# A change to a kernel

A Trainium2 kernel in raw Bass. Each change is traced through the code before it is run; then its result is given, and at the end why.

## The inputs

From the reference program:

~~~python
D_MODEL = 1024
BATCH = 1
SEQ = 256
DEPTH = 1
DEC_BATCH = 1
DEC_SEQ = 1024
PAST_LEN = 128
MIX_WIDTH = D_MODEL
ATTN_WIDTH = MIX_WIDTH // 2
FOURIER_WIDTH = MIX_WIDTH - ATTN_WIDTH
N_ATTN_HEADS = 4
ATTN_HEAD_V = ATTN_WIDTH // N_ATTN_HEADS
ATTN_HEAD_QK = ATTN_HEAD_V // 2
N_FOURIER_GROUPS = 4
FOURIER_GROUP = FOURIER_WIDTH // N_FOURIER_GROUPS
IN_PROJ_WIDTH = 3 * ATTN_WIDTH + FOURIER_WIDTH
Q_BLOCK = 128
PEER_HEADS = 8
PEER_N_KEYS = 128
PEER_N_EXPERTS = PEER_N_KEYS * PEER_N_KEYS
PEER_QUERY_DIM = 128
PEER_HALF = PEER_QUERY_DIM // 2
PEER_TOPK = 16
TOKEN_BLOCK = 128
LN_EPS = 1e-5
RMS_EPS = 1e-5
DEEPNORM_ALPHA = (2 * DEPTH) ** 0.25
DEEPNORM_BETA = (8 * DEPTH) ** -0.25
kernel_name = 'hybrid_diffattn_fnet_peer_encoder'
_drawn_inputs = setup_inputs
def setup_inputs(seed: int = 0) -> dict:
    key = jax.random.key(seed)
    ks = jax.random.split(key, 24)
    f32 = jnp.float32
    def nrm(k, shape, scale):
        return jax.random.normal(k, shape, f32) * scale
    col_scale = jnp.concatenate([jnp.ones((2 * ATTN_WIDTH,), f32),
                                 jnp.full((ATTN_WIDTH + FOURIER_WIDTH,), DEEPNORM_BETA, f32)])
    return {
        'x_prompt': nrm(ks[0], (BATCH, SEQ, D_MODEL), 1.0),
        'x_sample': nrm(ks[1], (DEC_BATCH, DEC_SEQ, D_MODEL), 1.0),
        'ln_in_g': 1.0 + nrm(ks[2], (D_MODEL,), 0.02),
        'ln_in_b': nrm(ks[3], (D_MODEL,), 0.02),
        'w_in': nrm(ks[4], (DEPTH, D_MODEL, IN_PROJ_WIDTH), D_MODEL ** -0.5) * col_scale,
        'lambda_q1': nrm(ks[5], (DEPTH, ATTN_HEAD_QK), 0.1),
        'lambda_k1': nrm(ks[6], (DEPTH, ATTN_HEAD_QK), 0.1),
        'lambda_q2': nrm(ks[7], (DEPTH, ATTN_HEAD_QK), 0.1),
        'lambda_k2': nrm(ks[8], (DEPTH, ATTN_HEAD_QK), 0.1),
        'subln_g': 1.0 + nrm(ks[9], (DEPTH, ATTN_HEAD_V), 0.02),
        'w_fourier': nrm(ks[10], (DEPTH, N_FOURIER_GROUPS, FOURIER_GROUP, FOURIER_GROUP),
                         FOURIER_GROUP ** -0.5 * DEEPNORM_BETA),
        'b_fourier': nrm(ks[11], (DEPTH, N_FOURIER_GROUPS, FOURIER_GROUP), 0.02),
        'w_out': nrm(ks[12], (DEPTH, MIX_WIDTH, D_MODEL), MIX_WIDTH ** -0.5 * DEEPNORM_BETA),
        'ln1_g': 1.0 + nrm(ks[13], (DEPTH, D_MODEL), 0.02),
        'ln1_b': nrm(ks[14], (DEPTH, D_MODEL), 0.02),
        'peer_wq': nrm(ks[15], (DEPTH, D_MODEL, PEER_HEADS * PEER_QUERY_DIM), D_MODEL ** -0.5),
        'peer_subkeys': nrm(ks[16], (DEPTH, PEER_HEADS, 2, PEER_N_KEYS, PEER_HALF), PEER_HALF ** -0.5),
        'peer_u': nrm(ks[17], (DEPTH, PEER_N_EXPERTS, D_MODEL), D_MODEL ** -0.5),
        'peer_v': nrm(ks[18], (DEPTH, PEER_N_EXPERTS, D_MODEL), DEEPNORM_BETA),
        'ln2_g': 1.0 + nrm(ks[19], (DEPTH, D_MODEL), 0.02),
        'ln2_b': nrm(ks[20], (DEPTH, D_MODEL), 0.02),
    }
def setup_inputs(seed=0):
    import zlib
    import numpy as np
    out = dict(_drawn_inputs(seed))
    spreads = {}
    factors = {}
    for name, (base, spread) in spreads.items():
        noise = np.random.default_rng([zlib.crc32(name.encode()), seed]).standard_normal(out[name].shape)
        drawn = base * np.exp(spread * noise) if base else spread * noise
        out[name] = __import__('jax').numpy.asarray(drawn.astype(out[name].dtype))
    for name, factor in factors.items():
        out[name] = (out[name] * factor).astype(out[name].dtype)
    return out
~~~

## The kernel

This version passes the check below. Parts that the changes do not touch are left out, as marked.

~~~python
from contextlib import ExitStack
import numpy as np
import concourse.bass as bass
from concourse import mybir
F32 = mybir.dt.float32
U32 = mybir.dt.uint32
F32R = mybir.dt.float32r
BF16 = mybir.dt.bfloat16
ALU = mybir.AluOpType
ACT = mybir.ActivationFunctionType
AX = mybir.AxisListType
P = 128
D = 1024
DC = D // P
S_PROMPT, S_SAMPLE = 256, 1024
NT = (S_PROMPT + S_SAMPLE) // P
T = NT * P
H = 4
HF = 4
DQK = 64
PH = 8
NK = 128
TOPK = 16
NSLOT = PH * TOPK
EPS = 1e-5
ALPHA = 2.0 ** 0.25
LAMBDA_INIT = 0.8 - 0.6
OUT_SCALE = 1.0 - LAMBDA_INIT
SLOPES = [2.0 ** (-8.0 * (h + 1) / H) for h in range(H)]
BATCHES = [(2, S_SAMPLE // P), (0, S_PROMPT // P)]
DIST_W = 2 * S_SAMPLE - P
RING = 8
NG = 4
ND = NT - NG
TD = ND * P
HN = TD // 2
NP = NK // 2
KP = NP // NG
SP_ = 2 * NSLOT // KP
GB_T = 4
NB = P // GB_T
SCORES_AT, LOAD_AT, EXP_AT = 16, 18, 26
HOT_G = 2
assert KP * NG == NP and SP_ * KP == 2 * NSLOT and 2 * HN == TD and SP_ % RING == 0
NEG = -3.0e38
DVE_ORDER = "1 v0 1 v1 5 g0 2 l0 2 u0 g1 a u1 1 a l1 1 a 1 a 1 a 1 a"
def token_blocks():
    return [(a, min(a + 512, T)) for a in range(0, T, 512)]
QUERY_BLOCKS = [(a, a + 2) for a in range(0, NT, 2)]
def build(nc, x, ln_g, ln_b, w_in, lq1, lk1, lq2, lk2, subln_g, w_f, b_f, w_out, ln1_g, ln1_b,
          wq, skt, pu, ut, pv, ln2_g, ln2_b, dft_sample, dft_prompt, dft_chan, gates, out):
    ctx = ExitStack()
    with ctx:
        origin = (nc.sbuf_base + 31) // 32 * 32
        def sb(name, at, cols, dt=F32):
            assert origin + 4 * (at + cols) <= nc.sbuf_usable_end
            return nc.alloc_sbuf_tensor_at(name, [P, cols], dt, offset=origin + 4 * at)
        def sem(name):
            return ctx.enter_context(nc.semaphore(name))
        BIG, XLN, QK, WB, GB, SM = 0, 20480, 30720, 40960, 49152, 51200
        big = sb("big", BIG, NT * 2 * D)
# ... lines 62 to 65 left out
        ident = sb("ident", SM, P)
# ... lines 67 to 98 left out
        def sm(cols):
            a = n_small[0]
            n_small[0] += cols
            assert n_small[0] <= 1200
            return small[:, a:a + cols]
# ... lines 104 to 109 left out
        gate = sm(NSLOT)
        iota_row = sm(P)
# ... lines 112 to 127 left out
        at = [0]
        def wk(cols):
            a = at[0]
            at[0] += cols
            assert at[0] <= NT * 2 * D - DC * T
            return big[:, DC * T + a:DC * T + a + cols]
# ... lines 134 to 137 left out
        idf = wk(PH * TOPK).bitcast(BF16)
        pabf = wk(NSLOT).bitcast(BF16).rearrange("p (c s) -> p c s", c=2)
        iab = wk(2 * NSLOT).rearrange("p (c s) -> p c s", c=2)
        eidf = wk(NSLOT)
        posu = wk(NSLOT).bitcast(U32).rearrange("p (h k) -> p h k", h=PH)
        pshift = wk(NSLOT).bitcast(U32)
        iu = wk(2 * PH * TOPK).bitcast(U32).rearrange("p (r k) -> p r k", r=2 * PH)
        hot = wk(16 * P).rearrange("p (w b n) -> p w b n", w=2, b=8)
        slot_t = wk(3 * P).rearrange("p (w t) -> p w t", w=3)
        idx = idx_sb[:, 0:NG * P].rearrange("p (t s) -> p t s", t=NG)
        idx_u = idx_sb[:, NG * P:]
        spread = [wbuf[:, :].rearrange("p (j t) -> p j t", j=NK), big[:, 0:8 * D].rearrange("p (j t) -> p j t", j=NK)]
        xh = xh_sb[:, :].rearrange("p (c t) -> p c t", c=DC)
        xl = xl_sb[:, :].rearrange("p (c t) -> p c t", c=DC)
        ah = ah_sb[:, :].rearrange("p (b e t) -> p b e t", b=2, e=2)
        al = al_sb[:, :].rearrange("p (b e t) -> p b e t", b=2, e=2)
        uh = uh_sb[:, :].rearrange("p (e c i) -> p e c i", e=2, c=DC)
        ul = ul_sb[:, :].rearrange("p (e c i) -> p e c i", e=2, c=DC)
        vh = vh_sb[:, :].rearrange("p (e d) -> p e d", e=2)
# ... lines 157 to 167 left out
        twin = [ctx.enter_context(nc.psum_tensor(f"twin{b}", [P, 1024], F32)) for b in range(4)]
        wide = twin[2:]
        act_psum = [t[:, :].rearrange("p (h n) -> p h n", h=2) for t in twin[:2]]
        def bank(n):
            return twin[n // 2][:, 512 * (n % 2):512 * (n % 2) + 512]
        def score_bank(t, c):
            return bank((6 if t <= NG + 1 else 2) + c % 2)
# ... lines 175 to 203 left out
        wq_mm, wq_ev = sem("wq_mm"), sem("wq_ev")
        sc_mm, sc_ev = sem("sc_mm"), sem("sc_ev")
        iota_done = sem("iota_done")
        sc_cur = sem("sc_cur")
        chain = sem("chain")
        scores_seen, slots_free = sem("scores_seen"), sem("slots_free")
        sc_used, best_sub, gate_exp = sem("sc_used"), sem("best_sub"), sem("gate_exp")
        retrieved = sem("retrieved")
        turn_mm, turn_ev = sem("turn_mm"), sem("turn_ev")
        hot_g, hot_v, hot_j = sem("hot_g"), sem("hot_v"), sem("hot_j")
        hot_dist = sem("hot_dist")
        g_mm, g_ev = sem("g_mm"), sem("g_ev")
        g_out = [sem(f"g_out{m}") for m in range(2)]
        xh_mm, xh_ev, xl_ev = sem("xh_mm"), sem("xh_ev"), sem("xl_ev")
        u_in = [sem(f"u_in{e}") for e in range(2)]
        v_in = [sem(f"v_in{e}") for e in range(2)]
        g_in = sem("g_in")
        uh_done, ul_done = sem("uh_done"), sem("ul_done")
        vh_done, vl_done = sem("vh_done"), sem("vl_done")
        h_mm, hid_done = sem("h_mm"), sem("hid_done")
# ... lines 224 to 233 left out
        USES = 2 * NSLOT // RING
        def use(t, s, v):
            return t * USES + (v * NSLOT + s) // RING + 1
        @block.sync
        def _(sp):
# ... lines 239 to 256 left out
            sp.dma_start(wf, w_f.rearrange("g c e -> c g e")).then_inc(four_in, 16)
            sp.dma_start(bf, b_f.rearrange("g e -> e g"), allow_slow_non_contiguous=True).then_inc(four_in, 16)
            for n in range(3):
                for k in range(2):
# ... lines 261 to 286 left out
            def store_gates(i, m):
                sp.wait_ge(g_ev, i * NB + (NB // 2 * (m + 1) + 4))
                sp.dma_start(g_by_i[:, :, bass.ds(i * P + 64 * m, 64)], spread[m]).then_inc(g_out[m], 16)
# ... lines 290 to 294 left out
            def load_u(c, e):
                sp.dma_start(raw[:, e, :], ut[bass.ds(c, 1), :, :].rearrange("a p n -> (a p) n"))\
                    .then_inc(u_in[e], 16)
            def load_gates(c):
                sp.wait_ge(gated, c + 1)
                sp.dma_start(g_in_sb, gates[bass.ds(c, 1), :, :].rearrange("a p n -> (a p) n")).then_inc(g_in, 16)
            def load_v(c, e):
                sp.dma_start(raw[:, e, :], v_by_j[bass.ds(c, 1), :, :].rearrange("a p n -> (a p) n"))\
                    .then_inc(v_in[e], 16)
# ... lines 304 to 334 left out
        def _(pool):
            pool.memset(ident[:, :], 0.0).then_inc(const_done, 1)
            pool.wait_ge(const_done, 1)
            pool.affine_select(out=ident[:, :], in_=ident[:, :], compare_op=ALU.not_equal, fill=1.0, base=0,
                               pattern=[[-1, P]], channel_multiplier=1).then_inc(const_done, 1)
            pool.wait_ge(dft_mm, 3 * 2 * HF)
            pool.iota(dist, pattern=[[-1, DIST_W]], base=S_SAMPLE - P, channel_multiplier=1,
                      allow_small_or_imprecise_dtypes=True).then_inc(iota_done, 1)
            pool.wait_ge(o_norm, NT)
            pool.wait_ge(ot_ev, NT)
            pool.iota(iota16, pattern=[[1, TOPK]], base=0, channel_multiplier=0,
                      allow_small_or_imprecise_dtypes=True).then_inc(iota_done, 1)
            pool.iota(iota_row, pattern=[[1, P]], base=0, channel_multiplier=0,
                      allow_small_or_imprecise_dtypes=True).then_inc(iota_done, 1)
            pool.wait_ge(iota_done, 3)
            with pool.Fori(0, ND) as i:
                pool.wait_ge(turn_ev, i + 1)
                for b in range(NB):
                    pool.wait_ge(g_mm, i * NB + b + 1)
                    pool.sem_inc(slots_free, 1)
                    for k in range(HOT_G):
                        t = GB_T * b + k
                        last = pool.tensor_scalar(hot[:, 0, 4 * (b % 2) + k, :], iota_row, slot_t[:, 0, t:t + 1],
                                                  slot_t[:, 2, t:t + 1], ALU.is_equal, ALU.mult)
                    last.then_inc(hot_g, 1)
            def tile(g, first, last):
                def copy_indices(dst, of, n):
                    pool.tensor_copy(dst, idx[:, bass.ds(of, 1), :].rearrange("p a s -> p (a s)"))\
                        .then_inc(idx_copied, 1)
                    pool.wait_ge(idx_copied, n)
                    pool.sem_inc(slots_free, 1)
                if first:
                    copy_indices(idx_u, 0, 1)
                for k in range(KP):
                    s = [k * SP_]
                    def gather(n):
                        for _ in range(n):
                            v, slot = divmod(s[0], NSLOT)
                            pool.wait_ge(row_used[s[0] % RING], use(g, slot, v))
                            pool.sem_inc(slots_free, 1)
                            pool.indirect_dma_start(
                                ring[s[0] % RING], None, (pu, pv)[v],
                                bass.IndirectOffsetOnAxis(ap=(idx_u, idx_v)[v][:, slot:slot + 1], axis=0))\
                                .then_inc(row_in[s[0] % RING], 16)
                            s[0] += 1
                    if k == KP // 2 - 1:
                        copy_indices(idx_v, g, g * 2 + 2)
                    if k == KP - 1 and not last:
                        pool.wait_ge(acts, g + 1)
                        copy_indices(idx_u, g + 1, g * 2 + 3)
                    gather(SP_)
                    assert s[0] == (k + 1) * SP_
            pool.wait_ge(started, 1)
            for k in range(RING):
                pool.sem_inc(row_used[k], 1)
            for m in range(2):
                pool.wait_ge(g_out[m], 16 * (ND + 1))
            tile(0, True, False)
            with pool.Fori(1, NG - 1) as g:
                tile(g, False, False)
            tile(NG - 1, False, True)
        def att_groups(u, k):
            per_head = sum(nt * ((nt + 3) // 4) for _, nt in BATCHES)
            h, r = divmod(u, NT)
            n = h * per_head
            for _, nt in BATCHES:
                g = (nt + 3) // 4
                if r < nt:
                    return n + r * g + k // 4
                n += nt * g
                r -= nt
        @block.scalar
        def _(act_e):
            def evac(dst, src, func=ACT.Copy, **kw):
                return nc.scalar.activation(dst, src, func, **kw)
            act_e.wait_ge(var_done, 1)
# ... lines 411 to 475 left out
            def load_scores(t):
                if t:
                    act_e.wait_ge(sc_used, t)
                for c in range(4):
                    act_e.wait_ge(sc_mm, 4 * t + c + 1)
                    last = evac(scur.rearrange("p r n -> p (r n)")[:, 512 * c:512 * c + 512], score_bank(t, c))
                    last.then_inc(sc_ev, 1)
                act_e.wait_ge(sc_ev, 4 * t + 4)
                act_e.sem_inc(sc_cur, 1)
            def gate_exps(t):
                act_e.wait_ge(best_sub, t + 1)
                flat = best.rearrange("p h k -> p (h k)")
                nc.scalar.activation(flat, flat, ACT.Exp).then_inc(gate_exp, 1)
            n = 0
            for k, (t0, t1) in enumerate(QUERY_BLOCKS):
# ... lines 491 to 495 left out
                for m in range(8):
                    act_e.wait_ge(wq_mm, n + 1)
                    evac(qkv[:, m, t0 * P:t1 * P], bank(4 + n % 2)[:, 0:(t1 - t0) * P]).then_inc(wq_ev, 1)
                    n += 1
                if k % 2 == 0:
                    if k:
                        gate_exps(k // 2 - 1)
                    load_scores(k // 2)
            for t in range(len(QUERY_BLOCKS) // 2, NG + 1):
                gate_exps(t)
                load_scores(t + 1)
            def hot_j_rows(i, b):
                act_e.wait_ge(g_mm, i * NB + b + 1)
                for k in range(GB_T):
                    t = GB_T * b + k
                    last = nc.scalar.activation(hot[:, 1, 4 * (b % 2) + k, :], iota_row, ACT.Abs,
                                                bias=slot_t[:, 1, t:t + 1], scale=-1.0)
                last.then_inc(hot_dist, 1)
            def finish_hot_j(i, b):
                act_e.wait_ge(hot_dist, i * NB + b + 1)
                rows = hot[:, 1, 4 * (b % 2):4 * (b % 2) + GB_T, :]
                nc.scalar.activation(rows, rows, ACT.Relu, bias=iota_row[:, 1:2], scale=-1.0).then_inc(hot_j, 1)
            def store_bank(i, b):
                if b % (NB // 2) == 0:
                    act_e.wait_ge(g_out[b // (NB // 2)], i * 16 + 16)
                act_e.wait_ge(g_mm, i * NB + b + 3)
                t0 = GB_T * (b % (NB // 2))
                evac(spread[b // (NB // 2)][:, :, t0:t0 + GB_T],
                     bank(4 + b % 4).rearrange("p (t j) -> p j t", t=GB_T)).then_inc(g_ev, 1)
            def spread_tile(i, left):
                act_e.wait_ge(turn_mm, i + 1)
                act_e.wait_ge(g_mm, i * NB + 2)
                evac(slot_t, bank(0)[:, 0:3 * P].rearrange("p (w t) -> p w t", w=3)).then_inc(turn_ev, 1)
                act_e.wait_ge(turn_ev, i + 1)
                for b in range(NB + 2):
                    if left > 1 and b == LOAD_AT:
                        load_scores(i + (NG + 2))
                    if left > 0 and b == EXP_AT:
                        gate_exps(i + (NG + 1))
                    if b < NB:
                        hot_j_rows(i, b)
                    if b >= 2:
                        store_bank(i, b - 2)
                    if b < NB:
                        finish_hot_j(i, b)
            act_e.sem_inc(g_ev, 4)
            act_e.sem_inc(hid_done, 2)
            for i in range(ND):
                spread_tile(i, min(2, ND - 1 - i))
            for n in range(2 * ND):
                t, half = divmod(n, 2)
                act_e.wait_ge(xh_mm, n + 1)
                evac(xh[:, 4 * half:4 * half + 4, t * P:(t + 1) * P],
                     bank(n % 8).rearrange("p (c t) -> p c t", c=4)).then_inc(xh_ev, 1)
            def hi_part(which, q, e):
                c = q * 2 + e
                if which == 0:
                    act_e.wait_ge(h_mm, c + 1)
                    act_e.wait_ge(u_in[e], q * 16 + 16)
                    evac(uh_sb[:, e * D:(e + 1) * D], raw[:, e, :]).then_inc(uh_done, 1)
                else:
                    act_e.wait_ge(y_mm, q * ND + 2 * ND)
                    act_e.wait_ge(v_in[e], q * 16 + 16)
                    evac(vh_sb[:, e * D:(e + 1) * D], raw[:, e, :]).then_inc(vh_done, 1)
            def load_x(g):
                evac(xcur, xn[:, bass.ds(g, 1), :].rearrange("p a n -> p (a n)")).then_inc(x_cur, 1)
            def peer_tile(g, last):
                for k in range(KP):
                    q = g * KP + k
                    def gelu(e):
                        c = q * 2 + e
                        act_e.wait_ge(h_mm, c + 3)
                        act_e.wait_ge(al_done, c + 2)
                        evac(hid.rearrange("p (h t) -> p h t", h=2),
                             act_psum[e][:, :, 0:HN], ACT.Gelu_apprx_tanh).then_inc(hid_done, 1)
                    def gated_hi(e):
                        act_e.wait_ge(gated, q * 2 + e + 2)
                        if e == 0:
                            act_e.wait_ge(y_mm, q * ND + ND)
                        evac(ah[:, k % 2, e, :], hid).then_inc(ah_done, 1)
                    for e in range(2):
                        gelu(e)
# ... lines 578 to 585 left out
                    if k == KP // 2 - 1:
                        act_e.wait_ge(acts, g + 1)
                        evac(gact, act, ACT.Gelu_apprx_tanh).then_inc(gacts, 1)
            act_e.wait_ge(started, 1)
            for e in range(2):
                act_e.wait_ge(u_in[e], 16)
                evac(uh_sb[:, e * D:(e + 1) * D], raw[:, e, :]).then_inc(uh_done, 1)
            act_e.wait_ge(g_out[1], 16 * (ND + 1))
            load_x(0)
# ... lines 595 to 600 left out
        def _(pe):
# ... lines 602 to 666 left out
            def scores(u):
                h, t0, nt, qt = units[u]
                q0, k0 = (t0 + qt) * P, t0 * P
                for c in range(2):
                    if u:
                        pe.wait_ge(biased, 2 * (u - 1) + c + 1)
                    rows = slice(c * DQK, (c + 1) * DQK)
                    for k in range(0, nt * P, 512):
                        w = min(512, nt * P - k)
                        last = nc.tensor.matmul(wide[c][:, k:k + w], qkv[rows, h, q0:q0 + P],
                                                qkv[rows, 4 + h, k0 + k:k0 + k + w], start=True, stop=True)
                    last.then_inc(s_mm, 1)
# ... lines 679 to 721 left out
            def scores_of(t):
                for n in range(4):
                    c, h4 = divmod(n, 2)
                    if t or n >= 2:
                        pe.wait_ge(sc_ev, 4 * t + n - 1)
                    rows = slice(c * DQK, (c + 1) * DQK)
                    for j in range(4):
                        h = 4 * h4 + j
                        last = nc.tensor.matmul(score_bank(t, n)[:, j * NK:(j + 1) * NK],
                                                qkv[rows, h, t * P:(t + 1) * P], sk[rows, h, :],
                                                start=True, stop=True)
                    last.then_inc(sc_mm, 1)
            n = 0
            for k, (t0, t1) in enumerate(QUERY_BLOCKS):
# ... lines 736 to 747 left out
                for m in range(8):
# ... lines 749 to 751 left out
                    for c in range(DC):
                        last = nc.tensor.matmul(bank(4 + n % 2)[:, 0:(t1 - t0) * P], w8[:, m, c, :],
                                                xt[:, c, t0 * P:t1 * P], start=(c == 0), stop=(c == DC - 1))
                    last.then_inc(wq_mm, 1)
                    n += 1
                if k % 2 == 0:
                    pe.wait_ge(wq_ev, n)
                    pe.wait_ge(sk_in, 16)
                    scores_of(k // 2)
            for t in range(len(QUERY_BLOCKS) // 2 + 1, NG + 2):
                scores_of(t)
            pe.wait_ge(sc_ev, 4 * (NG + 2))
            pe.sem_inc(g_mm, 2)
            pe.sem_inc(h_mm, 2)
            pe.sem_inc(y_mm, 2 * ND)
            for i in range(ND):
                pe.wait_ge(retrieved, i + (NG + 1))
                for w, m in enumerate((iab[:, 0, :], iab[:, 1, :], gate)):
                    last = nc.tensor.transpose(bank(0)[:, w * P:(w + 1) * P], m, ident[:, :])
                last.then_inc(turn_mm, 1)
                for b in range(NB):
                    pe.wait_ge(hot_g, i * NB + b + 1)
                    pe.wait_ge(hot_v, i * NB + b + 1)
                    pe.wait_ge(hot_j, i * NB + b + 1)
                    pe.wait_ge(g_ev, i * NB + b + 1)
                    for k in range(GB_T):
                        r = 4 * (b % 2) + k
                        last = nc.tensor.matmul(bank(4 + b % 4)[:, k * P:(k + 1) * P], hot[:, 0, r, :],
                                                hot[:, 1, r, :], start=True, stop=True)
                    last.then_inc(g_mm, 1)
                    if b == SCORES_AT and i + NG + 2 < NT:
                        scores_of(i + NG + 2)
            for n in range(2 * ND):
                t, half = divmod(n, 2)
                if n >= 8:
                    pe.wait_ge(xl_ev, n - 7)
                else:
                    pe.wait_ge(g_ev, ND * NB + 4)
                for c in range(4):
                    j = 4 * half + c
# ... lines 792 to 795 left out
            def activations(q, e):
                c = q * 2 + e
                pe.wait_ge(uh_done, c + 1)
                pe.wait_ge(ul_done, c + 2)
                pe.wait_ge(hid_done, c + 1)
                for k in range(DC):
                    for lhs, rhs in ((uh, xh), (uh, xl), (ul, xh)):
                        for h in range(2):
                            last = nc.tensor.matmul(
                                act_psum[e][:, h, 0:HN], lhs[:, e, k, :], rhs[:, k, h * HN:(h + 1) * HN],
                                start=(k == 0 and rhs is xh and lhs is uh), stop=(k == DC - 1 and lhs is ul))
                last.then_inc(h_mm, 1)
# ... lines 808 to 835 left out
        def _(dve):
            done = [0]
            def link(ins):
                done[0] += 1
                ins.then_inc(dve_chain, 1)
                dve.wait_ge(dve_chain, done[0])
            def ln_stats(t):
                for j in range(2):
                    link(nc.vector.bn_stats(stats[:, t, 6 * j:6 * j + 6], xn[:, t, 512 * j:512 * j + 512]))
                link(nc.vector.bn_aggr(mv[:, t, :], stats[:, t, :]))
            def ln_apply(which, ready):
                nc.vector.tensor_scalar(veps, mv[:, :, 1], EPS, None, ALU.add).then_inc(var_done, 1)
                dve.wait_ge(std_done, which + 1)
                link(nc.vector.reciprocal(rstd, std))
                dve.wait_ge(gain_in[which], 32)
                for t in range(NT):
                    r = xn[:, t, :]
                    link(nc.vector.scalar_tensor_tensor(out=r, in0=r, scalar=mv[:, t, 0:1], in1=g_row,
                                                        op0=ALU.subtract, op1=ALU.mult))
                    nc.vector.scalar_tensor_tensor(out=r, in0=r, scalar=rstd[:, t:t + 1], in1=b_row,
                                                   op0=ALU.mult, op1=ALU.add).then_inc(ready, 1)
# ... lines 857 to 872 left out
            def take_output(v, h, tq):
                dve.wait_ge(pv_mm, v + 1)
                o = vf[:, tq, 512 + h * P:512 + (h + 1) * P]
                nc.vector.tensor_copy(o, bank(2 + v % 2)[:, 0:P]).then_inc(o_ev, 1)
                dve.wait_ge(o_ev, v + 1)
                n = tq * H + h
                link(nc.vector.tensor_tensor_reduce(scratch, o, o, 1.0 / P, EPS, ALU.mult, ALU.add, ssq[:, n:n + 1]))
# ... lines 880 to 925 left out
            def step(ins):
                steps[0] += 1
                ins.then_inc(chain, 1)
                dve.wait_ge(chain, steps[0])
            def behind(ins):
                steps[0] += 1
                ins.then_inc(chain, 1)
                if steps[0] > 1:
                    dve.wait_ge(chain, steps[0] - 1)
            def restart():
                dve.wait_ge(chain, steps[0])
                dve.sem_clear(chain)
                steps[0] = 0
            def weight_lo(which, c, e):
                hi, lo, ready, done, used = ((uh_sb, ul_sb, uh_done, ul_done, h_mm),
                                             (vh_sb, vl_sb, vh_done, vl_done, y_mm))[which]
                dve.wait_ge(ready, c + 1)
                cols = slice(e * D, (e + 1) * D)
                nc.vector.tensor_tensor(lo[:, cols], raw[:, e, :], hi[:, cols].bitcast(F32), ALU.subtract)\
                    .then_inc(done, 1)
            def retrieval(t, gathers):
                def begin():
                    dve.wait_ge(sc_cur, t + 1)
                    dve.sem_inc(scores_seen, 1)
                def top8(k, two):
                    if steps[0]:
                        dve.wait_ge(chain, steps[0])
                    for v, _, row in two:
                        behind(nc.vector.max(v[:, 8 * k:8 * k + 8], row))
                    for v, i, row in two:
                        behind(nc.vector.max_index(i[:, 8 * k:8 * k + 8], v[:, 8 * k:8 * k + 8], row))
                    if k == 0:
                        for v, _, row in two:
                            behind(nc.vector.match_replace(row, v[:, 0:8], row, NEG))
                def rows(r, k):
                    if r == 0 and k == 0:
                        begin()
                    top8(k, [(vals[:, n, :], iu[:, n, :], scur[:, n, :]) for n in (r, r + 1)])
                def sums():
                    dve.wait_ge(chain, steps[0])
                    nc.vector.tensor_copy(idf, iu.rearrange("p r k -> p (r k)")).then_inc(sc_used, 1)
                    dve.wait_ge(sc_used, t + 1)
                    c4 = cand.rearrange("p (h a b) -> p h a b", h=PH, a=TOPK)
                    shape = [P, PH, TOPK, TOPK]
                    step(nc.vector.tensor_tensor(c4, vals[:, 0:PH, :].unsqueeze(3).broadcast_to(shape),
                                                 vals[:, PH:2 * PH, :].unsqueeze(2).broadcast_to(shape), ALU.add))
                def heads(h, k):
                    c = cand.rearrange("p (h n) -> p h n", h=PH)
                    top8(k, [(best[:, n, :], posu[:, n, :], c[:, n, :]) for n in (h, h + 1)])
                def positions():
                    dve.wait_ge(chain, steps[0])
                    flat = posu.rearrange("p h k -> p (h k)")
                    step(nc.vector.tensor_scalar(pshift, flat, 4, None, ALU.logical_shift_right))
                    step(nc.vector.tensor_copy(pabf[:, 0, :], pshift))
                    step(nc.vector.tensor_scalar(pshift, flat, TOPK - 1, None, ALU.bitwise_and))
                    step(nc.vector.tensor_copy(pabf[:, 1, :], pshift))
# ... lines 982 to 990 left out
                        rows = idf.rearrange("p (r k) -> p r k", r=2 * PH)[:, c * PH:(c + 1) * PH, :]
                        step(nc.vector.tensor_tensor(p4, p4, rows.unsqueeze(2).broadcast_to(shape), ALU.mult))
                    else:
                        step(nc.vector.tensor_reduce(iab[:, c, :], p3, AX.X, ALU.add))
                def indices():
                    if gathers:
                        step(nc.vector.scalar_tensor_tensor(out=eidf, in0=iab[:, 0, :], scalar=float(NK),
                                                            in1=iab[:, 1, :], op0=ALU.mult, op1=ALU.add))
                        step(nc.vector.tensor_copy(idx[:, bass.ds(t, 1), :].rearrange("p a s -> p (a s)"), eidf))
                def gates_a():
                    step(nc.vector.tensor_copy(mx8, best[:, :, 0]))
                    nc.vector.tensor_tensor(best, best, mx8.unsqueeze(2).broadcast_to([P, PH, TOPK]),
                                            ALU.subtract).then_inc(best_sub, 1)
                def gates_b():
                    dve.wait_ge(gate_exp, t + 1)
                    step(nc.vector.tensor_reduce(gsum, best, AX.X, ALU.add))
                    step(nc.vector.reciprocal(gsum, gsum))
                    dst = gates_g[:, bass.ds(t, 1), :].rearrange("p a s -> p (a s)") if gathers else gate
                    nc.vector.tensor_tensor(dst.rearrange("p (h k) -> p h k", h=PH), best,
                                            gsum.unsqueeze(2).broadcast_to([P, PH, TOPK]), ALU.mult)\
                        .then_inc(retrieved, 1)
# ... lines 1012 to 1014 left out
                return out_p + [indices, gates_b]
            dve.wait_ge(iota_done, 3)
            with dve.Fori(0, NG) as t:
                for piece in retrieval(t, True):
                    piece()
                restart()
            for piece in retrieval(NG, False):
                piece()
            restart()
            def hot_rows(i, b):
                dve.wait_ge(g_mm, i * NB + b + 1)
                for k in range(HOT_G, GB_T):
                    t = GB_T * b + k
                    last = nc.vector.tensor_scalar(hot[:, 0, 4 * (b % 2) + k, :], iota_row, slot_t[:, 0, t:t + 1],
                                                   slot_t[:, 2, t:t + 1], ALU.is_equal, ALU.mult)
                last.then_inc(hot_v, 1)
            with dve.Fori(0, ND - 1) as i:
                dve.wait_ge(turn_ev, i + 1)
                pieces = retrieval(i + (NG + 1), False)
                for b in range(NB):
                    for piece in pieces[(b * len(pieces) + NB - 1) // NB:((b + 1) * len(pieces) + NB - 1) // NB]:
                        piece()
                    hot_rows(i, b)
                restart()
            dve.wait_ge(turn_ev, ND)
            for b in range(NB):
                hot_rows(ND - 1, b)
            for n in range(2 * ND):
                t, half = divmod(n, 2)
                cols = slice(t * P, (t + 1) * P)
                rows = slice(4 * half, 4 * half + 4)
                dve.wait_ge(xh_ev, n + 1)
                nc.vector.tensor_tensor(xl[:, rows, cols], bank(n % 8).rearrange("p (c t) -> p c t", c=4),
                                        xh[:, rows, cols].bitcast(F32), ALU.subtract).then_inc(xl_ev, 1)
            dve.wait_ge(xl_ev, 2 * ND)
            dve.sem_inc(started, 1)
# ... lines 1051 to 1059 left out
            def tile(g, first, last):
                y = xn[:, bass.ds(g, 1), :].rearrange("p a n -> p (a n)")
                def slot(s):
# ... lines 1063 to 1067 left out
                    else:
# ... lines 1069 to 1074 left out
                        else:
                            nc.vector.scalar_tensor_tensor(out=acc, in0=ring[k], scalar=coef[:, c:c + 1], in1=acc,
                                                           op0=ALU.mult, op1=ALU.add).then_inc(row_used[k], 1)
                def merge():
                    for c in (NSLOT - 2, NSLOT - 1):
                        dve.wait_ge(row_used[c % RING], use(g, c, 1) + 1)
                    nc.vector.tensor_tensor(y, y, xcur, ALU.add).then_inc(merged, 1)
                def coefficients():
                    for k in range(RING):
                        dve.wait_ge(row_used[k], use(g, NSLOT - RING + k, 0) + 1)
                    dve.sem_inc(acts, 1)
                    dve.wait_ge(gacts, g + 1)
                    nc.vector.tensor_tensor(coef, gact, gates_g[:, bass.ds(g, 1), :].rearrange("p a s -> p (a s)"),
                                            ALU.mult).then_inc(coefs, 1)
                    nc.vector.tensor_scalar(y, xcur, ALPHA, None, ALU.mult).then_inc(coefs, 1)
                    dve.wait_ge(coefs, g * 2 + 2)
                def gated_part(q, e):
                    dve.wait_ge(hid_done, q * 2 + e + 3)
                    dve.wait_ge(g_in, q * 32 + 16 * (e + 1))
                    nc.vector.tensor_tensor(hid, hid, g_in_sb, ALU.mult).then_inc(gated, 1)
                def lo_part(q, par, e):
                    dve.wait_ge(ah_done, q * 2 + e + 1)
                    nc.vector.tensor_tensor(al[:, par, e, :], hid, ah[:, par, e, :].bitcast(F32),
                                            ALU.subtract).then_inc(al_done, 1)
                dve.wait_ge(x_cur, g + 1)
                for k in range(KP):
# ... lines 1101 to 1126 left out
            def add(q, t):
                n = q * ND + (t - ND)
                dve.wait_ge(y_mm, n + (2 * ND + 1))
                dve.wait_ge(y_add, n + 1)
                nc.vector.tensor_tensor(xn[:, NG + t, :], xn[:, NG + t, :], wide[t % 2][:, :], ALU.add)\
                    .then_inc(y_add, 1)
# ... lines 1133 to 1146 left out
def dft_tables(n, scale):
    a = 2.0 * np.pi * ((np.arange(n)[:, None] * np.arange(n)[None, :]) % n) / n
    return np.cos(a) * scale, np.sin(a) * scale
def kernel(**inputs):
# ... lines 1151 to 1171 left out
    for name, a in arrays.items():
        feed[f"in_{name}"] = _np.ascontiguousarray(a)
        args.append(nc.dram_tensor(f"in_{name}", a.shape, F32, kind="ExternalInput").ap())
    args.append(nc.dram_tensor("spread_gates", (NK, P, TD), F32, kind="Internal").ap())
    args.append(nc.dram_tensor("out_y", (T, D), F32, kind="ExternalOutput").ap())
# ... lines 1177 to 1181 left out
~~~

## The check

Each version is built for the chip and then run in the instruction-level simulator with its race detector on. The run must end, and the outputs must be finite and agree with the reference within bounds. A version can fail by a data race, a semaphore race, a deadlock, NaN or inf, wrong values, a read of memory that it has not written, or a refusal by the build. The simulator fills memory that was never written with NaN and refuses most reads of bytes that still belong to an earlier tile.

## Change 1, to the kernel above

~~~diff
--- before.py
+++ after.py
@@ -144,6 +144,14 @@
         iu = wk(2 * PH * TOPK).bitcast(U32).rearrange("p (r k) -> p r k", r=2 * PH)
         hot = wk(16 * P).rearrange("p (w b n) -> p w b n", w=2, b=8)
         slot_t = wk(3 * P).rearrange("p (w t) -> p w t", w=3)
+        xq = wk(3 * NSLOT).bitcast(BF16).rearrange("p (q c s) -> p q c s", q=3, c=2)
+        sq = wk(NSLOT).bitcast(BF16).rearrange("p (c s) -> p c s", c=2)
+        stack = wk(4 * NSLOT).bitcast(BF16).rearrange("p (r c s) -> p r c s", r=4, c=2)
+        ident_h = wk(P // 2).bitcast(BF16)
+        tab = big[:, 8 * D:10 * D].bitcast(BF16).rearrange("p (g k n) -> p g k n", g=8, k=4)
+        hot_flat = hot.rearrange("p w b n -> p (w b n)")
+        val, digit1, digit0 = (hot_flat[:, k * NK:(k + 1) * NK] for k in range(3))
+        pick32 = hot_flat[:, 3 * NK:3 * NK + 32]
         idx = idx_sb[:, 0:NG * P].rearrange("p (t s) -> p t s", t=NG)
         idx_u = idx_sb[:, NG * P:]
         spread = [wbuf[:, :].rearrange("p (j t) -> p j t", j=NK), big[:, 0:8 * D].rearrange("p (j t) -> p j t", j=NK)]
@@ -210,8 +218,9 @@
         sc_used, best_sub, gate_exp = sem("sc_used"), sem("best_sub"), sem("gate_exp")
         retrieved = sem("retrieved")
         turn_mm, turn_ev = sem("turn_mm"), sem("turn_ev")
-        hot_g, hot_v, hot_j = sem("hot_g"), sem("hot_v"), sem("hot_j")
-        hot_dist = sem("hot_dist")
+        hot_g, hot_i, hot_j = sem("hot_g"), sem("hot_i"), sem("hot_j")
+        tab_step, tab_done = sem("tab_step"), sem("tab_done")
+        dist_mm = sem("dist_mm")
         g_mm, g_ev = sem("g_mm"), sem("g_ev")
         g_out = [sem(f"g_out{m}") for m in range(2)]
         xh_mm, xh_ev, xl_ev = sem("xh_mm"), sem("xh_ev"), sem("xl_ev")
@@ -347,6 +356,35 @@
             pool.iota(iota_row, pattern=[[1, P]], base=0, channel_multiplier=0,
                       allow_small_or_imprecise_dtypes=True).then_inc(iota_done, 1)
             pool.wait_ge(iota_done, 3)
+            pool.wait_ge(wq_mm, 8 * len(QUERY_BLOCKS))
+            made = [0]
+            def then(ins):
+                made[0] += 1
+                ins.then_inc(tab_step, 1)
+                pool.wait_ge(tab_step, made[0])
+            then(pool.iota(val[0:32, :], pattern=[[-1, 16], [0, 8]], base=8, channel_multiplier=0,
+                           allow_small_or_imprecise_dtypes=True))
+            then(pool.tensor_scalar(val[0:32, :], val[0:32, :], 0.25, None, ALU.mult))
+            then(pool.iota(val[32:64, :], pattern=[[0, 16], [-2, 8]], base=0, channel_multiplier=0,
+                           allow_small_or_imprecise_dtypes=True))
+            then(pool.memset(val[64:96, :], 1.0))
+            then(pool.iota(digit1[96:128, :], pattern=[[1, 16], [0, 8]], base=-8, channel_multiplier=0,
+                           allow_small_or_imprecise_dtypes=True))
+            then(pool.iota(digit0[96:128, :], pattern=[[0, 16], [1, 8]], base=0, channel_multiplier=0,
+                           allow_small_or_imprecise_dtypes=True))
+            then(pool.tensor_tensor(digit1[96:128, :], digit1[96:128, :], digit1[96:128, :], ALU.mult))
+            then(pool.tensor_tensor(digit0[96:128, :], digit0[96:128, :], digit0[96:128, :], ALU.mult))
+            then(pool.tensor_tensor(val[96:128, :], digit1[96:128, :], digit0[96:128, :], ALU.add))
+            then(pool.memset(pick32, 0.0))
+            for r in range(4):
+                then(pool.affine_select(out=pick32, in_=pick32, compare_op=ALU.not_equal, fill=1.0, base=-32 * r,
+                                        pattern=[[-1, 32]], channel_multiplier=1))
+            then(pool.tensor_copy(ident_h, ident[:, :]))
+            then(pool.memset(stack[96:128, :, :, :].rearrange("p r c s -> p (r c s)"), 1.0))
+            for m in range(32):
+                pool.tensor_scalar(tab[:, m // 4, m % 4, :], val, pick32[:, m:m + 1], None, ALU.mult)\
+                    .then_inc(tab_done, 1)
+            pool.wait_ge(tab_done, 32)
             with pool.Fori(0, ND) as i:
                 pool.wait_ge(turn_ev, i + 1)
                 for b in range(NB):
@@ -505,27 +543,31 @@
                 gate_exps(t)
                 load_scores(t + 1)
             def hot_j_rows(i, b):
+                act_e.wait_ge(dist_mm, i * NB + b + 1)
                 act_e.wait_ge(g_mm, i * NB + b + 1)
-                for k in range(GB_T):
+                nc.scalar.activation(hot[:, 1, 4 * (b % 2):4 * (b % 2) + GB_T, :].rearrange("p k n -> p (k n)"),
+                                     bank(4 + b % 2), ACT.Relu, bias=iota_row[:, 1:2], scale=-1.0).then_inc(hot_j, 1)
+            def hot_i_rows(i, b):
+                for k in range(HOT_G, GB_T):
                     t = GB_T * b + k
-                    last = nc.scalar.activation(hot[:, 1, 4 * (b % 2) + k, :], iota_row, ACT.Abs,
-                                                bias=slot_t[:, 1, t:t + 1], scale=-1.0)
-                last.then_inc(hot_dist, 1)
-            def finish_hot_j(i, b):
-                act_e.wait_ge(hot_dist, i * NB + b + 1)
-                rows = hot[:, 1, 4 * (b % 2):4 * (b % 2) + GB_T, :]
-                nc.scalar.activation(rows, rows, ACT.Relu, bias=iota_row[:, 1:2], scale=-1.0).then_inc(hot_j, 1)
+                    c = (k - HOT_G) * NK
+                    last = nc.scalar.activation(hot[:, 0, 4 * (b % 2) + k, :], bank(b % 2)[:, c:c + NK], ACT.Relu,
+                                                bias=slot_t[:, 2, t:t + 1], scale=slot_t[:, 1, t:t + 1])
+                last.then_inc(hot_i, 1)
             def store_bank(i, b):
                 if b % (NB // 2) == 0:
                     act_e.wait_ge(g_out[b // (NB // 2)], i * 16 + 16)
                 act_e.wait_ge(g_mm, i * NB + b + 3)
                 t0 = GB_T * (b % (NB // 2))
                 evac(spread[b // (NB // 2)][:, :, t0:t0 + GB_T],
-                     bank(4 + b % 4).rearrange("p (t j) -> p j t", t=GB_T)).then_inc(g_ev, 1)
+                     bank(6 + b % 2).rearrange("p (t j) -> p j t", t=GB_T)).then_inc(g_ev, 1)
             def spread_tile(i, left):
                 act_e.wait_ge(turn_mm, i + 1)
                 act_e.wait_ge(g_mm, i * NB + 2)
-                evac(slot_t, bank(0)[:, 0:3 * P].rearrange("p (w t) -> p w t", w=3)).then_inc(turn_ev, 1)
+                evac(stack[0:96, :, :, :].rearrange("p r c s -> p (r c s)"), twin[1][0:96, :])
+                evac(slot_t[:, 0, :], bank(0)[:, 0:P])
+                evac(slot_t[:, 1, :], bank(0)[:, P:2 * P], scale=-1.0)
+                evac(slot_t[:, 2, :], bank(0)[:, P:2 * P]).then_inc(turn_ev, 1)
                 act_e.wait_ge(turn_ev, i + 1)
                 for b in range(NB + 2):
                     if left > 1 and b == LOAD_AT:
@@ -537,7 +579,7 @@
                     if b >= 2:
                         store_bank(i, b - 2)
                     if b < NB:
-                        finish_hot_j(i, b)
+                        hot_i_rows(i, b)
             act_e.sem_inc(g_ev, 4)
             act_e.sem_inc(hid_done, 2)
             for i in range(ND):
@@ -764,19 +806,40 @@
             pe.sem_inc(g_mm, 2)
             pe.sem_inc(h_mm, 2)
             pe.sem_inc(y_mm, 2 * ND)
+            pe.wait_ge(tab_done, 32)
+            def distances(i, b):
+                r, g = divmod(b, 8)
+                nc.tensor.matmul(bank(4 + b % 2), stack[:, r, 1, :], tab[:, g, :, :].rearrange("p k n -> p (k n)"),
+                                 start=True, stop=True)
+                nc.tensor.matmul(bank(b % 2)[:, 0:(GB_T - HOT_G) * NK], stack[:, r, 0, :],
+                                 tab[:, g, HOT_G:GB_T, :].rearrange("p k n -> p (k n)"), start=True, stop=True)\
+                    .then_inc(dist_mm, 1)
             for i in range(ND):
                 pe.wait_ge(retrieved, i + (NG + 1))
-                for w, m in enumerate((iab[:, 0, :], iab[:, 1, :], gate)):
-                    last = nc.tensor.transpose(bank(0)[:, w * P:(w + 1) * P], m, ident[:, :])
+                if i:
+                    pe.wait_ge(sc_ev, 4 * min(i + NG + 2, NT))
+                for w, m in enumerate((iab[:, 0, :], gate)):
+                    nc.tensor.transpose(bank(0)[:, w * P:(w + 1) * P], m, ident[:, :])
+                for r in range(4):
+                    for q in range(3):
+                        last = nc.tensor.matmul(twin[1][32 * q:32 * q + 32, 256 * r:256 * r + 256],
+                                                ident_h[:, 32 * r:32 * r + 32],
+                                                xq[:, q, :, :].rearrange("p c s -> p (c s)"), start=True, stop=True,
+                                                tile_position=(0, 32 * q))
                 last.then_inc(turn_mm, 1)
+                pe.wait_ge(turn_ev, i + 1)
+                for b in range(2):
+                    distances(i, b)
                 for b in range(NB):
+                    pe.wait_ge(hot_j, i * NB + b + 1)
+                    pe.wait_ge(hot_i, i * NB + b + 1)
+                    if b + 2 < NB:
+                        distances(i, b + 2)
                     pe.wait_ge(hot_g, i * NB + b + 1)
-                    pe.wait_ge(hot_v, i * NB + b + 1)
-                    pe.wait_ge(hot_j, i * NB + b + 1)
-                    pe.wait_ge(g_ev, i * NB + b + 1)
+                    pe.wait_ge(g_ev, i * NB + b + 3)
                     for k in range(GB_T):
                         r = 4 * (b % 2) + k
-                        last = nc.tensor.matmul(bank(4 + b % 4)[:, k * P:(k + 1) * P], hot[:, 0, r, :],
+                        last = nc.tensor.matmul(bank(6 + b % 2)[:, k * P:(k + 1) * P], hot[:, 0, r, :],
                                                 hot[:, 1, r, :], start=True, stop=True)
                     last.then_inc(g_mm, 1)
                     if b == SCORES_AT and i + NG + 2 < NT:
@@ -997,6 +1060,17 @@
                         step(nc.vector.scalar_tensor_tensor(out=eidf, in0=iab[:, 0, :], scalar=float(NK),
                                                             in1=iab[:, 1, :], op0=ALU.mult, op1=ALU.add))
                         step(nc.vector.tensor_copy(idx[:, bass.ds(t, 1), :].rearrange("p a s -> p (a s)"), eidf))
+                    else:
+                        whole = iu.rearrange("p (c h) k -> p c (h k)", c=2)
+                        step(nc.vector.tensor_copy(whole, iab))
+                        step(nc.vector.tensor_scalar(whole, whole, 7, None, ALU.bitwise_and))
+                        step(nc.vector.tensor_copy(xq[:, 1, :, :], whole))
+                        step(nc.vector.scalar_tensor_tensor(out=xq[:, 0, :, :], in0=iab, scalar=-64.0,
+                                                            in1=xq[:, 1, :, :], op0=ALU.add, op1=ALU.subtract))
+                        step(nc.vector.scalar_tensor_tensor(out=sq, in0=xq[:, 0, :, :], scalar=1.0 / 64.0,
+                                                            in1=xq[:, 0, :, :], op0=ALU.mult, op1=ALU.mult))
+                        step(nc.vector.tensor_tensor(xq[:, 2, :, :], xq[:, 1, :, :], xq[:, 1, :, :], ALU.mult))
+                        step(nc.vector.tensor_tensor(xq[:, 2, :, :], xq[:, 2, :, :], sq, ALU.add))
                 def gates_a():
                     step(nc.vector.tensor_copy(mx8, best[:, :, 0]))
                     nc.vector.tensor_tensor(best, best, mx8.unsqueeze(2).broadcast_to([P, PH, TOPK]),
@@ -1021,24 +1095,11 @@
             for piece in retrieval(NG, False):
                 piece()
             restart()
-            def hot_rows(i, b):
-                dve.wait_ge(g_mm, i * NB + b + 1)
-                for k in range(HOT_G, GB_T):
-                    t = GB_T * b + k
-                    last = nc.vector.tensor_scalar(hot[:, 0, 4 * (b % 2) + k, :], iota_row, slot_t[:, 0, t:t + 1],
-                                                   slot_t[:, 2, t:t + 1], ALU.is_equal, ALU.mult)
-                last.then_inc(hot_v, 1)
             with dve.Fori(0, ND - 1) as i:
                 dve.wait_ge(turn_ev, i + 1)
-                pieces = retrieval(i + (NG + 1), False)
-                for b in range(NB):
-                    for piece in pieces[(b * len(pieces) + NB - 1) // NB:((b + 1) * len(pieces) + NB - 1) // NB]:
-                        piece()
-                    hot_rows(i, b)
+                for piece in retrieval(i + (NG + 1), False):
+                    piece()
                 restart()
-            dve.wait_ge(turn_ev, ND)
-            for b in range(NB):
-                hot_rows(ND - 1, b)
             for n in range(2 * ND):
                 t, half = divmod(n, 2)
                 cols = slice(t * P, (t + 1) * P)
~~~

### Trace

**Step 1. The hunks in order.**
- Work area: adds `xq`, `sq`, `stack`, `ident_h` through `wk`; `tab` lies on `big[:, 8D:10D]`; `val`, `digit1`, `digit0`, `pick32` lie on `hot`.
- Semaphores: `hot_v`, `hot_dist` go; `hot_i`, `tab_step`, `tab_done`, `dist_mm` come.
- Pool: builds `tab`, `ident_h` and rows 96:128 of `stack` before the tile loop.
- Scalar: `hot_j_rows` reads banks 4/5, `hot_i_rows` reads banks 0/1, `store_bank` reads banks 6/7, and `spread_tile` fills `stack` and three `slot_t` planes.
- PE: two transposes, 12 small matmuls into banks 2/3, `distances` into 4/5 and 0/1, products into 6/7.
- Vector: `indices` makes `xq` when not gathering; `hot_rows` is removed.

**Step 2. Sizes.** `xq` takes 384 words, `sq` 128, `stack` 512, `ident_h` 64: 1088 new words. As bf16 they hold 3·2·128, 2·128, 4·2·128 and 128 elements, which match the views. The printed `wk` calls sum to 3584 of 10240; lines 134 to 137 are left out, so the total cannot be formed. `tab` has 2048 words = 4096 bf16 = 8·4·128.

**Step 3. Is `tab` free memory?** `DC * T` is 10240 = 10D, so the area below `wk` ends exactly where `tab` ends. `spread[1]` is `big[:, 0:8D]`, 8192 columns, and stops where `tab` starts. The wq matmuls read `xt`; Pool waits `wq_mm` for 8·5 = 40, all of them. The placement of `raw` and `xh_sb` is left out. The `xh` evacuations at least follow PE's last tile read, through `xh_mm`.

**Step 4. Table contents.** `val` rows 0:32 hold (8−a)/4, rows 32:64 hold −2c, rows 64:96 hold 1, and rows 96:128 hold (a−8)²+c², for n = 8a+c. All 128 rows are written, each behind `then`. `pick32` is 1 where p−32r−j = 0, so at p mod 32 = j. Hence `tab[32q+u, m]` is `val` only for u = m. The largest entry is 64+49 = 113, exact in bf16; quarters up to 2 are exact too.

**Step 5. Operand contents.** With x = 8A+l, the vector code makes q1 = x&7 = l, q0 = x−64−l = 8(A−8), and `sq` = q0²/64 = (A−8)². q2 = l²+(A−8)² is at most 113. All are exact. The U32 view `whole` receives `iab`, then `bitwise_and`, then a copy to bf16; each is a `step` with a wait, so no same-engine read is stale. `iu` was already consumed by `sums` into `idf`, and the next search rewrites it.

**Step 6. Does the stack pick the right token?** The matmul with `ident_h[:, 32r:32r+32]` puts `xq[32r+u, q]` at partition 32q+u, columns 256r+(c s). `distances` uses r = b//8, g = b%8. For b = 13: r = 1, g = 5, m = 20+k, token 52+k = 4b+k. The product is −2(A−8)(a−8) −2lc + q2 + (a−8)²+c² = (A−a)²+(l−c)², zero only at the match. `Relu(1−d)` gives the one-hot.

**Step 7. Is the gate sign right?** The second transpose is now `gate`, at columns P:2P. `slot_t[:, 1]` is its negative and `slot_t[:, 2]` the gate. `hot_i_rows` gives Relu(gate − gate·d): gate at d = 0, otherwise zero or negative clipped to zero, since a softmax gate is positive. Pool still reads planes 0 and 2 for k = 0, 1. Scalar covers k = 2, 3 from `tab[:, g, HOT_G:GB_T]`, columns 0:256. All four rows are supplied.

**Step 8. PSUM legality.** The small matmuls have K = 128 and M = 32 at output partitions 0, 32, 64, matching `tile_position=(0, 32 * q)`. Each writes 256 columns inside one bank. A second `start=True` in a bank clears bits, not data, by the Trainium skill's PSUM page, and nothing accumulates here. The evacuation of partitions 0:96 reads only written bytes. `distances` fills 512 fp32 columns, one bank.

**Step 9. Banks 6/7.** `g_ev` starts at 4 and `g_mm` at 2. PE at b waits `g_ev >= i*NB+b+3`: b = 0, i = 0 needs 3, already held; b = 2 needs 5, the store of b = 0. At i = 1, b = 0 needs 35 = 4+31, so store 30 on bank 6 is done; b = 1 needs 36, store 31. `store_bank(i, b-2)` waits `g_mm` for i·32+b+1 = 2+i·32+(b−1), product b−2 complete. Before tile 0, scores on banks 6/7 are closed by `sc_ev` 24.

**Step 10. Banks 4/5 and 0/1.** `distances(b+2)` follows waits on `hot_j` and `hot_i` of b, the two readers. Tile i+1 transposes into bank 0 after `hot_i` of b = 31. Initial distances follow `turn_ev`, after the bank 0 evacuations. Four Scalar instructions precede that increment, but only the last carries it; the Trainium skill's PSUM page calls this engine's queue strict FIFO, and the readers wait on the last.

**Step 11. Banks 2/3.** Could `scores_of` data be overwritten? Tile 0 at b = 16 issues t = 6. Tile 1 waits `sc_ev` 4·7 = 28, so all four loads are complete. Tile 5 waits 40, the final total; no wait is impossible.

**Step 12. Reuse of `hot`, `slot_t`, `stack`, `xq`.** Scalar waits `g_mm` i·32+b+1, so product b−2 has released its half. `spread_tile` waits `g_mm` i·32+2, all products of the previous tile, and these follow its distance matmuls and Pool's rows. Vector rewrites `xq` only after `turn_ev` i+1, behind `turn_mm`. PE reads it after `retrieved`, incremented in `gates_b`, placed after `indices`.

**Step 13. Can the loops block?** Scalar at b does `hot_j`, store b−2, `hot_i`; PE at b needs `hot_j`, `hot_i`, then store b−2. Pool needs product b−2 only. At b = 18 Scalar needs `sc_used` from Vector; Vector now runs retrieval without per-b waits. At b = 26 Scalar needs `best_sub`, made before Vector waits `gate_exp`. No ring forms. Pool's wait for `wq_mm` comes after its iotas, and nothing before wq's end needs the table.

**Step 14. Removed waits.** `hot_rows` took `g_mm` and `turn_ev` waits with it. The later `xl` writes wait on `xh_ev`, which follows PE's `g_ev` 196 = 6·32+4, every store. Scratch `val` in `hot` is finished at `tab_done` 32; Pool waits it, and PE waits it before any distance that lets Scalar write `hot`.

**Step 15. Weighing.** No fault follows from the printed lines. The riskiest new access is the stack build into banks 2/3, shared with later scores; `pe.wait_ge(sc_ev, 4 * min(i + NG + 2, NT))` closes it. What remains is the unseen space total, the placement of `raw`, and the builder's view of the two-level iota patterns. The forecast is a pass.

Verdict before the run: it passes the check (chance of passing: 82 in 100).

### Result

The version passed the check. It also gave the right result on a Trainium2 chip.

## Why change 1 passed

A near version failed with a data race:

~~~text
PsumBankConflict: PSUM bank conflict (core 0): Activation READ(twin0) and the earlier PE WRITE(twin0) both use PSUM bank 1, partitions 0-31, and nothing orders them: the earlier instruction is PE instruction #2014 and engine Activation is only synchronized with PE instructions through #2012.
Prior Instruction I-10589 :  PE Matmult out=[dt.float32@twin0_set+768:[[1024, 128], [1, 256]]] in=[dt.bfloat16@big_49_set+17152:[[40960, 128], [1, 256]], dt.bfloat16@big_49_set+39424:[[40960, 128], [1, 128]]] start_tensor_calc=True stop_tensor_calc=True tile_size=(128, 128) tile_position=(0, 0)  update:S[dist_mm]++1
[cut]
~~~

From that version to this one:

~~~diff
--- before.py
+++ after.py
@@ -551,6 +551,6 @@
                 for k in range(HOT_G, GB_T):
                     t = GB_T * b + k
-                    c = 256 * (b % 2) + (k - HOT_G) * NK
-                    last = nc.scalar.activation(hot[:, 0, 4 * (b % 2) + k, :], bank(1)[:, c:c + NK], ACT.Relu,
+                    c = (k - HOT_G) * NK
+                    last = nc.scalar.activation(hot[:, 0, 4 * (b % 2) + k, :], bank(b % 2)[:, c:c + NK], ACT.Relu,
                                                 bias=slot_t[:, 2, t:t + 1], scale=slot_t[:, 1, t:t + 1])
                 last.then_inc(hot_i, 1)
@@ -812,6 +812,5 @@
                 nc.tensor.matmul(bank(4 + b % 2), stack[:, r, 1, :], tab[:, g, :, :].rearrange("p k n -> p (k n)"),
                                  start=True, stop=True)
-                c = 256 * (b % 2)
-                nc.tensor.matmul(bank(1)[:, c:c + 256], stack[:, r, 0, :],
+                nc.tensor.matmul(bank(b % 2)[:, 0:(GB_T - HOT_G) * NK], stack[:, r, 0, :],
                                  tab[:, g, HOT_G:GB_T, :].rearrange("p k n -> p (k n)"), start=True, stop=True)\
                     .then_inc(dist_mm, 1)
~~~

The tight place is PSUM bank 0/1, where Scalar reads gate distances while PE is one step ahead. PE issues `distances(i, 0)` and `distances(i, 1)` back to back. Scalar's `hot_i_rows` for b = 0 is ordered behind the distance matmuls by `dist_mm` at `i * NB + b + 1`, which covers the matmuls of b = 0 and not those of b = 1; the `g_mm` wait beside it covers only earlier products.

In the passing version both sides use `bank(b % 2)`. The b + 1 write is in the other bank, and `distances(i, b + 2)`, which returns to the same bank, follows the waits on `hot_j` and `hot_i` of b. `bank(4 + b % 2)` alternates in the same way.

The near version kept both steps in `bank(1)`, split only by `c = 256 * (b % 2)`. Its message names PE #2014 writing twin0+768, which is bank 1 from column 256: an odd b. Activation was synchronized through #2012. With two matmuls per step, #2012 is likely the even step's `dist_mm` matmul and #2014 the odd step's.

Disjoint columns do not help. The deciding rule is on the Trainium skill's PSUM page: two engines must be kept apart by bank and quadrant, not by address. The message applies the same rule.

The trace in hindsight. The forecast was right. Step 10 decided it: `distances(b+2)` follows `hot_j` and `hot_i` of b, the readers of those banks. It did not spell out that the write of b + 1, unordered against those reads, is harmless only because it falls in the other bank; the near run shows that this is what matters. Step 15 named banks 2/3 as the riskiest access; the tighter one was 0/1. The pass settles the doubts on the unseen space total, the placement of `raw` and the two-level iota patterns for this build, which rested on left-out lines or builder behaviour.

To carry over. When a matmul runs one step ahead of an evacuating engine, check that consecutive steps alternate whole PSUM banks, since disjoint columns of one bank still collide, and that the step returning to a bank waits for that bank's last reader.
